# A change to a kernel

A Trainium2 kernel in Tile. Each change is traced through the code before it is run; then its result is given, and at the end why.

## The inputs

From the reference program:

~~~python
D_MODEL = 2048
BATCH = 1
SEQ = 256
DEPTH = 2
N_MIXERS = 2
BLOCK = 128
NEG_INF = -1e30
RMS_EPS = 1e-6
FOX_HEAD_DIM = 64
FOX_HEADS = D_MODEL // FOX_HEAD_DIM
FOX_WIDTH = FOX_HEADS * FOX_HEAD_DIM
FOX_IN = 4 * FOX_WIDTH + FOX_HEADS
SWA_HEAD_DIM = 64
SWA_Q_HEADS = D_MODEL // SWA_HEAD_DIM
SWA_KV_HEADS = SWA_Q_HEADS // 8
SWA_GROUP = SWA_Q_HEADS // SWA_KV_HEADS
SWA_WINDOW = 128
SWA_WIDTH = SWA_Q_HEADS * SWA_HEAD_DIM
SWA_KV_WIDTH = SWA_KV_HEADS * SWA_HEAD_DIM
SWA_IN = 2 * SWA_WIDTH + 2 * SWA_KV_WIDTH
ROPE_THETA = 500000.0
ROT_DIM = SWA_HEAD_DIM // 4
N_FOX_LAYERS = (DEPTH + 1) // 2
N_SWA_LAYERS = DEPTH // 2
kernel_name = "fox_swa_sink_interleaved_gated_hybrid"
_drawn_inputs = setup_inputs
def setup_inputs(seed: int = 0) -> dict:
    key = jax.random.key(seed)
    ks = jax.random.split(key, 10)
    x = jax.random.normal(ks[0], (BATCH, SEQ, D_MODEL), jnp.float32)
    norm_g = 1.0 + 0.02 * jax.random.normal(ks[1], (DEPTH, D_MODEL), jnp.float32)
    fox_w_in = jax.random.normal(ks[2], (N_FOX_LAYERS, D_MODEL, FOX_IN), jnp.float32) * D_MODEL ** -0.5
    fox_b_f = (jnp.linspace(1.0, 6.0, FOX_HEADS, dtype=jnp.float32)[None, :]
               + 0.1 * jax.random.normal(ks[3], (N_FOX_LAYERS, FOX_HEADS), jnp.float32))
    fox_w_out = jax.random.normal(ks[4], (N_FOX_LAYERS, FOX_WIDTH, D_MODEL), jnp.float32) * FOX_WIDTH ** -0.5
    swa_w_in = jax.random.normal(ks[5], (N_SWA_LAYERS, D_MODEL, SWA_IN), jnp.float32) * D_MODEL ** -0.5
    swa_sinks = 0.5 * jax.random.normal(ks[6], (N_SWA_LAYERS, SWA_Q_HEADS), jnp.float32)
    swa_w_out = jax.random.normal(ks[7], (N_SWA_LAYERS, SWA_WIDTH, D_MODEL), jnp.float32) * SWA_WIDTH ** -0.5
    final_g = 1.0 + 0.02 * jax.random.normal(ks[8], (D_MODEL,), jnp.float32)
    return {"x": x, "norm_g": norm_g, "fox_w_in": fox_w_in, "fox_b_f": fox_b_f,
            "fox_w_out": fox_w_out, "swa_w_in": swa_w_in, "swa_sinks": swa_sinks,
            "swa_w_out": swa_w_out, "final_g": final_g}
def setup_inputs(seed=0):
    import zlib
    import numpy as np
    out = dict(_drawn_inputs(seed))
    spreads = {}
    factors = {'norm_g': 6.62, 'swa_sinks': 60.662, 'final_g': 8.166}
    for name, (base, spread) in spreads.items():
        noise = np.random.default_rng([zlib.crc32(name.encode()), seed]).standard_normal(out[name].shape)
        drawn = base * np.exp(spread * noise) if base else spread * noise
        out[name] = __import__('jax').numpy.asarray(drawn.astype(out[name].dtype))
    for name, factor in factors.items():
        out[name] = (out[name] * factor).astype(out[name].dtype)
    return out
~~~

## The kernel

This version passes the check below. Parts that the changes do not touch are left out, as marked.

~~~python
from contextlib import ExitStack
import numpy as np
import concourse.bass as bass
import concourse.tile as tile
from concourse import mybir
from concourse.masks import make_identity
from concourse._compat import with_exitstack
F32 = mybir.dt.float32
F32R = mybir.dt.float32r
AF = mybir.ActivationFunctionType
ALU = mybir.AluOpType
AX = mybir.AxisListType
P = 128
S = 256
D = 2048
KT = D // P
H = 32
HD = 64
KVH = 4
ROT = 16
EPS = 1e-6
HP = 200
WARM = 7
V_PARTS = (1, (1, 1), 1, 2, 2, (3, 3), 2)
QK_PARTS = (1, (1, 1), 1, 2, 2, 4, 4)
NORM0 = 74
FORGET = 8
FORGOT = 20
SINK = 8
BIAS = 14
SCALE_DUE = 8
FOX_DUE = ((18, 46), (50, 76), 106)
FOX_ODD = ((18, 46), (50, 76), 116)
FOX_FIRST = ((58, 94, 12, 32), (74, 108), 124)
FOX_NEXT = ((26, 54), (56, 86), 116)
SWA_DUE = ((29, 53), (48, 70), 80)
SECOND = 10
HALVES = 2
QBUFS = 1
KBUFS = 1
WBUFS = 5
LOOK = WBUFS - 2
NEG = -1e30
LOWEST = -3.4e38
SCALE = HD ** -0.5
@with_exitstack
def trunk(
# ... lines 48 to 50 left out
    g_d: bass.AP,
    bf_d: bass.AP,
    vf_d: bass.AP,
    fox_in_d: bass.AP,
# ... lines 55 to 62 left out
):
    nc = tc.nc
    def mm(*args, **kw):
        tc.keep_in_program_order(nc.tensor.matmul(*args, **kw))
    def transpose(out, in_, ident):
        tc.keep_in_program_order(nc.tensor.transpose(out, in_, ident))
    cpool = ctx.enter_context(tc.tile_pool(name="const", bufs=1))
    g_sb = cpool.tile([P, 3, KT], F32, name="g_sb")
    nc.scalar.dma_start(out=g_sb, in_=g_d)
    big = ctx.enter_context(tc.tile_pool(name="big", bufs=1))
    wpool = ctx.enter_context(tc.tile_pool(name="weights", bufs=WBUFS))
    work = ctx.enter_context(tc.tile_pool(name="work", bufs=2))
    dram = ctx.enter_context(tc.tile_pool(name="dram", bufs=1, space=bass.MemoryType.DRAM))
    ps_acc = ctx.enter_context(tc.tile_pool(name="ps_acc", bufs=2, space=bass.MemoryType.PSUM))
    ps_s = ctx.enter_context(tc.tile_pool(name="ps_s", bufs=1, space=bass.MemoryType.PSUM))
    ps_t = ctx.enter_context(tc.tile_pool(name="ps_t", bufs=2, space=bass.MemoryType.PSUM))
    xs = big.tile([P, KT, 2, S], F32R, name="xs")
    ys = big.tile([P, KT, 2, S], F32R, name="ys")
    xT = big.tile([P, KT, S], F32, name="xT")
    nc.scalar.preload_act_table_set("natural_log_exp_and_others")
    clock = [0]
    due = {}
    def after(steps, fn):
        due.setdefault(clock[0] + max(steps, 1), []).append(fn)
    def tick():
        clock[0] += 1
        for fn in due.pop(clock[0], ()):
            with tc.high_priority(HP):
                fn()
    bf_sb = cpool.tile([H, 1], F32, name="bf_sb")
    nc.gpsimd.dma_start(out=bf_sb, in_=bf_d)
    ones = cpool.tile([P, P], F32, name="ones")
    nc.vector.memset(ones, 1.0)
    warm = ps_s.tile([P, 2, 512], F32, tag="S", name="warm")[:, 0, :]
    for _ in range(WARM):
        mm(warm[:, 0:P], ones, ones, start=True, stop=True)
    def fill_where_not(ap, pattern, base, mult):
        return nc.gpsimd.affine_select(
            out=ap, in_=ap, compare_op=ALU.is_ge, fill=NEG, base=base,
            pattern=pattern, channel_multiplier=mult,
        )
    def inv_rms(sums, name, columns, ps):
        for i, a in enumerate(sums):
            mm(ps[:, 0:S], ones, a, start=i == 0, stop=i == len(sums) - 1)
        n = S
# ... lines 108 to 115 left out
        v = cpool.tile([P, S + 2], F32, tag="rms_v", name=f"v_{name}")[:, 0:n]
        nc.vector.tensor_scalar(v, ps[:, 0:n], 1.0 / D, EPS, op0=ALU.mult, op1=ALU.add)
        r = cpool.tile([P, S + 2], F32, tag="rms_r", name=f"r_{name}", bufs=2)[:, 0:n]
        nc.scalar.activation(r, v, AF.Ln)
        nc.scalar.activation(r, r, AF.Exp, scale=-0.5)
        t = cpool.tile([P, S + 2], F32, tag="rms_t", name=f"t_{name}")[:, 0:n]
# ... lines 122 to 125 left out
    def split_x(kt, layer):
        g = g_sb[:, layer, kt : kt + 1]
        nc.scalar.activation(xs[:, kt, 0, :], xT[:, kt, :], AF.Copy, scale=g)
        nc.vector.scalar_tensor_tensor(
            out=xs[:, kt, 1, :], in0=xT[:, kt, :], scalar=g, in1=xs[:, kt, 0, :].bitcast(F32),
            op0=ALU.mult, op1=ALU.subtract,
        )
    class Unit:
        def __init__(self, pieces, kind, consume, n=256, acts=None, halves=True, stages=(), acc=None, apart=None):
            self.kind, self.consume, self.n, self.halves = kind, consume, n, halves
            self.stages, self.acc = stages, acc or (ps_acc, "acc")
            self.apart = apart
            self.acts = xs if acts is None else acts
            self.parts, kt = [], 0
            for src, sizes in pieces:
                off = 0
                for s in sizes:
                    self.parts.append((src, off, sum(sizes), kt, s))
                    off += s
                    kt += s
            assert kt == KT
            self.ps = [None, None]
    loaded = {}
    state = {}
    def load(unit, p):
        src, off, total, kt0, s = unit.parts[p]
        n = unit.n
        if off == 0:
            given = unit.stages[p] if p < len(unit.stages) else None
            if given is None:
                raw = wpool.tile([P, 2048], F32, tag="wraw", name="wraw", bufs=3)
            else:
                pool, tag, size, bufs = given
                raw = pool.tile([P, size], F32, tag=tag, name="wraw", bufs=bufs)
            raw = raw[:, 0 : total * n]
            if isinstance(src, tuple):
                raw = raw.rearrange("p (g k n) -> p g k n", g=2, k=total)
                for g in range(2):
                    nc.sync.dma_start(out=raw[:, g], in_=src[g])
                raw = raw.rearrange("p g k n -> p k g n")
            else:
                raw = raw.rearrange("p (k n) -> p k n", n=n)
                nc.sync.dma_start(out=raw, in_=src)
            unit.raw = raw
        raw = unit.raw[:, off : off + s, :]
        w = wpool.tile([P, 2048], F32R, tag="w", name="w")
        w = w[:, 0 : 2 * s * n].rearrange("p (k h n) -> p k h n", h=2, n=n)
        high, low = w[:, :, 0, :], w[:, :, 1, :]
        if isinstance(src, tuple):
            high, low = (a.rearrange("p k (g n) -> p k g n", g=2) for a in (high, low))
        state["split"] = nc.scalar.copy(high, raw)
        nc.vector.tensor_tensor(out=low, in0=raw, in1=high.bitcast(F32), op=ALU.subtract)
        loaded[unit, p] = w
    def block(unit, p, c):
        _, _, _, kt0, s = unit.parts[p]
        w, a = loaded[unit, p], unit.acts
        if p == 0 and (c == 0 or unit.apart):
            pool, tag, banks = unit.apart if c == 1 else (*unit.acc, 2)
            ps = pool.tile([P, banks, 512], F32, tag=tag, name="acc")
            if unit.apart:
                unit.ps[c] = ps[:, 0, :]
            else:
                unit.ps, unit.both = [ps[:, i, :] for i in range(2)], ps
        n = unit.n if unit.kind == "tok" else S
        both, ps = unit.ps[c], unit.ps[c][:, 0:n]
        cs = slice(c * P, (c + 1) * P)
        def operands(i):
            kt = kt0 + i
            if unit.kind == "tok":
                return a[:, kt, 0, cs], a[:, kt, 1, cs], w[:, i]
            return w[:, i, 0, cs], w[:, i, 1, cs], a[:, kt]
        first, last = kt0 == 0, kt0 + s == KT
        ops = [operands(i) for i in range(s)]
        if unit.halves:
            for i, (sh, _, mv) in enumerate(ops):
                mm(both, sh, mv.rearrange("p h n -> p (h n)"), start=first and i == 0, stop=False)
                if i % 2:
                    tick()
            if s % 2:
                tick()
            for i, (_, sl, mv) in enumerate(ops):
                mm(ps, sl, mv[:, 0, :], start=False, stop=last and i == s - 1)
                if i % 2:
                    tick()
        elif n == 512:
            for i, (sh, sl, mv) in enumerate(ops):
                mm(ps, sh, mv[:, 0, :], start=first and i == 0, stop=False)
                mm(ps, sh, mv[:, 1, :], start=False, stop=False)
                tick()
                mm(ps, sl, mv[:, 0, :], start=False, stop=last and i == s - 1)
                tick()
        else:
            for i, (sh, sl, mv) in enumerate(ops):
                mm(ps, sh, mv[:, 0, :], start=first and i == 0, stop=False)
                mm(ps, sl, mv[:, 0, :], start=False, stop=False)
            for i, (sh, _, mv) in enumerate(ops):
                mm(ps, sh, mv[:, 1, :], start=False, stop=last and i == s - 1)
                tick()
        if p == len(unit.parts) - 1:
            if unit.apart:
                unit.consume(c, both)
            elif c == 1 and unit.kind == "tok":
                for i in range(2):
                    unit.consume(i, unit.ps[i])
            elif c == 1:
                unit.consume(unit.both)
    def low_half(ps):
        s = work.tile([P, 2, S], F32, tag="half", name="half", bufs=HALVES)
        nc.scalar.copy(s, ps[:, :, S : 2 * S])
        return s
    def each(row):
        return row.unsqueeze(1).to_broadcast([P, 2, S])
    def whole(src, kind, consume, **kw):
        return Unit([(src[q], [4, 4]) for q in range(2)], kind, consume, **kw)
    def silu(z):
        e = work.tile([P, 2, S], F32, tag="gate_e", name="gate_e", bufs=1)[:, 0 : z.shape[1], :]
        nc.scalar.activation(e, z, AF.Abs)
        nc.scalar.activation(e, e, AF.Exp, scale=-1.0)
        nc.scalar.activation(e, e, AF.Ln, bias=1.0)
        nc.vector.scalar_tensor_tensor(
            out=e, in0=z, scalar=0.0, in1=e, op0=ALU.min, op1=ALU.subtract
        )
        nc.scalar.activation(e, e, AF.Exp)
        nc.vector.tensor_mul(z, z, e)
    def gate_consumer(get_r, group):
        def consume(ps):
            g = group.gt = work.tile([P, 2, S], F32, tag="gt", name="gt", bufs=3)
            nc.vector.tensor_add(g, ps[:, :, 0:S], low_half(ps))
            nc.vector.tensor_mul(g, g, each(get_r()[:, 0:S]))
            silu(g)
        return consume
    BLK = ((slice(0, P), 0), (slice(P, 3 * P), 1))
    def exps(st, nm):
        l = work.tile([P, 2, 2], F32, tag="l", name="l")
        for hh in range(2):
            for rng, qb in BLK:
                nc.scalar.activation(
                    st[:, hh, rng], st[:, hh, rng], AF.Exp,
                    bias=nm[:, qb, hh : hh + 1], accum_out=l[:, qb, hh : hh + 1],
                )
        return l
    def normalise(st, l):
        rl = work.tile([P, 2, 2], F32, tag="rl", name="rl")
        nc.vector.reciprocal(rl, l)
        for hh in range(2):
            for rng, qb in BLK:
                nc.vector.tensor_scalar_mul(st[:, hh, rng], st[:, hh, rng], rl[:, qb, hh : hh + 1])
    TOP, BOTTOM = slice(0, HD), slice(HD, P)
    def stack_q(t):
        q2 = work.tile([P, 2, 2, S], F32R, tag="q2", name="q2", bufs=QBUFS)
        for hh, (w, other) in enumerate(((TOP, BOTTOM), (BOTTOM, TOP))):
            nc.scalar.copy(q2[w, :, hh, :], t[w])
            nc.vector.tensor_sub(q2[other, :, hh, :], t[w], q2[w, :, hh, :].bitcast(F32))
        return [q2[:, j] for j in range(2)]
    class Pair:
        def __init__(self, j, operands, scale, soft, prepare):
            self.j, self.operands, self.scale, self.soft = j, operands, scale, soft
            self.prepare = prepare
        def early(self):
            self.bias = self.prepare()
        def product(self, out, hh, qb, keys):
            q2, kk = self.operands()
            mm(out, q2[:, hh, qb * P : (qb + 1) * P], kk[hh][:, :, 0:keys], start=True, stop=True)
        def reduce(self, high, hh, rng, qb):
            st = self.st[:, hh, rng]
            nc.vector.tensor_tensor_reduce(
                out=st, in0=high, in1=st, scale=self.scale, scalar=LOWEST,
                op0=ALU.add, op1=ALU.max, accum_out=self.mx[:, qb, hh : hh + 1],
            )
        def s(self):
            self.st = work.tile([P, 2, 3 * P], F32, tag="st", name="st")
            self.mx = work.tile([P, 2, 2], F32, tag="mx", name="mx")
            rng, qb = BLK[1]
            ps = ps_s.tile([P, 2, 512], F32, tag="S", name="ps_s")
            for hh in range(2):
                self.product(ps[:, hh], hh, qb, S)
            nc.vector.tensor_add(self.st[:, :, rng], ps[:, :, S:], self.bias[:, :, rng])
            for hh in range(2):
                self.reduce(ps[:, hh, 0:S], hh, rng, qb)
            after(self.second, self.s_first)
        def s_first(self):
            rng, qb = BLK[0]
            ps = ps_s.tile([P, 2, 512], F32, tag="S", name="ps_s")[:, 0, :]
            ps = ps.rearrange("p (h a k) -> p h a k", h=2, k=P)
            for hh in range(2):
                self.product(ps[:, hh], hh, qb, P)
            nc.vector.tensor_add(self.st[:, :, rng], ps[:, :, 1, :], self.bias[:, :, rng])
            for hh in range(2):
                self.reduce(ps[:, hh, 0, :], hh, rng, qb)
            self.soft(self.st, self.mx)
        def t(self, hh, group):
            pt = ps_t.tile([P, 512], F32, tag="T", name="pt")
            for b in range(3):
                transpose(pt[:, b * P : (b + 1) * P], self.st[:, hh, b * P : (b + 1) * P], ident)
            if self.j == 0:
                pool, tag = group.pts_home
                group.pts[hh] = pool.tile([P, 2, 3 * P], F32, tag=f"{tag}{hh}", name="pts", bufs=1)
            nc.scalar.copy(group.pts[hh][:, self.j, :], pt[:, 0 : 3 * P])
        def later(self, group, s, t, second=SECOND, bias=BIAS):
            self.second = second
            after(s - bias, self.early)
            after(s, self.s)
            after(t, lambda: self.t(0, group))
            after(t + 4, lambda: self.t(1, group))
    class JointPair(Pair):
        def s(self):
            self.st = work.tile([P, 2, 3 * P], F32, tag="st", name="st")
            self.mx = work.tile([P, 2, 2], F32, tag="mx", name="mx")
            ps = ps_s.tile([P, 2, 512], F32, tag="S", name="ps_s2")
# ... lines 335 to 344 left out
            (rng0, _), (rng1, _) = BLK
            nc.vector.tensor_add(self.st[:, :, rng0], first[:, :, 1, :], self.bias[:, :, rng0])
            for hh in range(2):
                self.reduce(first[:, hh, 0, :], hh, rng0, 0)
            for hh in range(2):
                nc.vector.tensor_tensor_reduce(
                    out=self.st[:, hh, rng1], in0=ps[:, hh, 0:S], in1=self.bias[:, hh, rng1],
                    scale=self.scale, scalar=LOWEST, op0=ALU.add, op1=ALU.max,
                    accum_out=self.mx[:, 1, hh : hh + 1],
                )
            self.soft(self.st, self.mx)
    class Group:
        pts_home = work, "pts"
        def attend(self, kt, due, shared):
            self.pts = [None, None]
            self.kt = kt
            for j, steps in enumerate(due[0:2]):
                self.pair(j).later(self, *steps)
            if shared is not None:
                after(due[2], lambda: self.values(shared))
        def values(self, groups):
            psys = []
            for G in groups or [self]:
                psy = ps_t.tile([P, 512], F32, tag="T", name="psy")
                psys.append(psy)
                for js in [slice(0, 2)] if groups else [slice(j, j + 1) for j in range(2)]:
                    for hh in range(2):
                        o = psy[hh * HD : (hh + 1) * HD, :].rearrange("p (j n) -> p j n", j=2)[:, js, :]
                        p = G.pts[hh][:, js, :]
                        v = [G.v_of(js.start, b, hh) for b in range(2)]
                        mm(o, v[0], p[:, :, 0:S], start=True, stop=False)
                        mm(o[:, :, P:S], v[1], p[:, :, S : 3 * P], start=False, stop=True)
            for G, psy in zip(groups or [self], psys):
                y = G.gt
                out = ys[:, G.kt : G.kt + 2]
                nc.vector.tensor_mul(y, psy.rearrange("p (j n) -> p j n", j=2), y)
                nc.scalar.copy(out[:, :, 0, :], y)
                nc.vector.tensor_sub(out[:, :, 1, :], y, out[:, :, 0, :].bitcast(F32))
    fox_scope = tc.tile_pool(name="fox", bufs=2)
    fox = fox_scope.__enter__()
    r0 = lambda: state["r0"]
    negc_d = dram.tile([H, 3 * P], F32, name="negc_d")
    cq = fox.tile([P, 2, H], F32, name="cq", bufs=1)
    once = fox.tile([P, 2, 3 * P], F32, tag="bc", name="once").rearrange("p a b -> p (a b)")
    ones_row, z, a = (once[0:H, i * S : (i + 1) * S] for i in range(3))
    nc.gpsimd.memset(ones_row, 1.0)
    def forget(zt):
        pt = ps_t.tile([P, 512], F32, tag="T", name="pt_z")
# ... lines 393 to 397 left out
        nc.scalar.activation(a, a, AF.Ln, bias=1.0)
        nc.vector.scalar_tensor_tensor(out=z, in0=z, scalar=0.0, in1=a, op0=ALU.min, op1=ALU.subtract)
        c = fox.tile([H, S], F32, name="c", bufs=1)
# ... lines 401 to 404 left out
        def back():
            pt = ps_t.tile([P, 512], F32, tag="T", name="pt_c")
            for th in range(2):
                transpose(pt[:, th * H : (th + 1) * H], c[:, th * P : (th + 1) * P], ident[0:H, 0:H])
            state["forgot"] = True
            nc.vector.tensor_copy(cq, pt[:, 0 : 2 * H].rearrange("p (t h) -> p t h", t=2))
        after(FORGOT, back)
    def scaled(out, ps, scale):
        nc.scalar.activation(out, ps[:, 0:256], AF.Copy, scale=scale)
        nc.vector.scalar_tensor_tensor(
            out=out, in0=ps[:, 256:512], scalar=scale, in1=out, op0=ALU.mult, op1=ALU.add
        )
    class FoxGroup(Group):
        def __init__(self, g):
            self.g = g
        def q(self, ps):
            t = fox.tile([P, 2, S], F32, tag="q", name="q", bufs=1)
            nc.vector.tensor_add(t, ps[:, :, 0:S], low_half(ps))
            nc.vector.tensor_mul(t, t, each(state["r08"][:, 0:S]))
            self.qT = stack_q(t)
        def k(self, ps):
            t = fox.tile([P, 2, S], F32, tag="k", name="k", bufs=1)
            nc.vector.tensor_add(t, ps[:, :, 0:S], low_half(ps))
            nc.vector.tensor_mul(t, t, each(r0()[:, 0:S]))
            kk = self.kT = fox.tile([P, 2, 2, 2, S], F32R, tag="kk", name="kk", bufs=KBUFS)
# ... lines 430 to 437 left out
        def v_pair(self, other):
            def consume(c, ps):
                if c == 0:
                    self.vt = fox.tile([P, 2, 512], F32, tag="vg", name="vg", bufs=1)
                    self.vg, other.vg = [None, None], [None, None]
                nc.scalar.mul(self.vt[:, c, :], ps, r0()[:, S + c : S + c + 1])
                self.vg[c], other.vg[c] = (self.vt[:, c, i * 256 : (i + 1) * 256] for i in range(2))
            return consume
        def v(self, c, ps):
            if c == 0:
                self.vt = fox.tile([P, 2, 512], F32, tag="vg", name="vg", bufs=1)
# ... lines 449 to 458 left out
        def pair(self, j):
            h0 = 4 * self.g + 2 * j
            def bias():
                assert "forgot" in state
                bc = fox.tile([P, 2, 3 * P], F32, tag="bc", name="bc")
                nc.gpsimd.dma_start(out=bc, in_=negc_d[h0 : h0 + 2, :].partition_broadcast(P))
                for hh in range(2):
                    diagonal = bc[:, hh, :].rearrange("p (b k) -> p b k", k=P)[:, 0:3:2, :]
                    filled = fill_where_not(diagonal, [[0, 2], [-1, P]], 0, 1)
                if h0 == SINK:
                    with tc.issue_after(filled.ins):
                        nc.gpsimd.dma_start(out=state["sink"], in_=sink_d.partition_broadcast(P))
                return bc
            def soft(st, mx):
                c2 = cq[:, :, h0 : h0 + 2]
                nc.vector.tensor_add(mx, mx, c2)
                nc.vector.tensor_sub(mx, c2, mx)
                normalise(st, exps(st, mx))
            def operands():
                return self.qT[j], (self.kT[:, j, 0], self.kT[:, j, 1])
            return Pair(j, operands, 1.0, soft, bias)
        def v_of(self, j, b, hh):
            return self.vg[b][:, (2 * j + hh) * HD : (2 * j + hh + 1) * HD]
    def cut(source, sizes):
        sizes = [list(n) if isinstance(n, tuple) else [n] for n in sizes]
        ends = np.cumsum([sum(n) for n in sizes]).tolist()
        return [(source(b - sum(n), b), n) for b, n in zip(ends, sizes)]
    units = []
    groups = [FoxGroup(g) for g in range(8)]
    for g, G in enumerate(groups):
        if g == 0:
            half, gt, st = (work, "half", 2 * S, HALVES), (work, "gt", 2 * S, 3), (work, "st", 6 * P, 2)
            uv = Unit(
                cut(lambda a, b: vf_d[:, a:b], V_PARTS), "tok", G.v, n=256 + H, halves=False, apart=(ps_t, "T", 1),
                stages=(
                    (work, "pts0", 6 * P, 1), (work, "pts1", 6 * P, 1), None, st, st, (fox, "bc", 6 * P, 2),
                ),
            )
            uq, uk = (
                Unit(
                    cut(lambda a, b, w=fox_in_d[i, 0]: w[a // 8][:, a % 8 : a % 8 + b - a], QK_PARTS),
                    "wgt", consume, stages=(half, (fox, own, 2 * S, 1), None, gt) + more, acc=acc,
                )
                for i, own, consume, more, acc in (
                    (0, "q", G.q, (gt,), None), (1, "k", G.k, ((fox, "vg", 4 * S, 1),), (ps_s, "S")),
                )
            )
            units += [uv, uq, uk, whole(fox_in_d[3, g], "wgt", gate_consumer(r0, G))]
            continue
        uq = whole(fox_in_d[0, g], "wgt", G.q)
        uk = whole(fox_in_d[1, g], "wgt", G.k)
        ug = whole(fox_in_d[3, g], "wgt", gate_consumer(r0, G))
        if g == 7:
            units += [uq, uk, ug, whole(fox_in_d[2, g], "tok", G.v)]
        elif g % 2:
            pieces = [
                (tuple(fox_in_d[2, i, q // 2, :, q % 2 * 4 : q % 2 * 4 + 4, :] for i in (g, g + 1)), [2, 2])
                for q in range(4)
            ]
            units += [uq, uk, Unit(pieces, "tok", G.v_pair(groups[g + 1]), n=512, halves=False), ug]
        else:
            units += [uq, uk, ug]
    def out_units(src, done):
        def consumer(u):
            def consume(ps):
                x = xT[:, 2 * u : 2 * u + 2, :]
                nc.vector.tensor_add(x, low_half(ps), x)
                nc.vector.tensor_add(x, ps[:, :, 0:S], x)
                for c in range(2):
                    done(2 * u + c)
            return consume
        first = [
            Unit(
                [(src[u, 0], [4, 4]), (src[u, 1][:, 0:4, :], [4]), (src[u, 1][:, 4:8, :], [4])],
                "wgt", consumer(u), acts=ys, acc=(ps_s, "S") if u == 2 else None,
            )
            for u in range(3)
        ]
        return first + [whole(src[u], "wgt", consumer(u), acts=ys) for u in range(3, 8)]
    def square_into(sums, m):
        s = work.tile([P, 2, S], F32, tag="half", name="sq", bufs=HALVES)[:, 0, :]
        nc.scalar.activation(s, xT[:, m, :], AF.Square)
        if m == 0:
            acc = cpool.tile([P, S], F32, tag="ssq", name="acc", bufs=2)
            sums.append(acc)
            nc.gpsimd.tensor_copy(acc, s)
        else:
            nc.gpsimd.tensor_add(sums[0], sums[0], s)
    sums1, sums2 = [], []
    swa = None
    def to_layer1(m):
        split_x(m, 1)
        square_into(sums1, m)
        if m == KT - 1:
            def norm():
                nonlocal swa
                fox_scope.__exit__(None, None, None)
                swa = ctx.enter_context(tc.tile_pool(name="swa", bufs=2))
                state["r1"] = r = inv_rms(
                    sums1, "n1", True, ps_s.tile([P, 2, 512], F32, tag="S", name="ps_n1")[:, 0, :]
                )
                rope = swa.tile([P, 2, S], F32, name="rope_c", bufs=1)
                nc.sync.dma_start(out=rope, in_=rope_d)
                nc.vector.tensor_mul(rope, rope, r[:, 0:S].unsqueeze(1).to_broadcast([P, 2, S]))
                state["rr"] = rope
                after(20, tail_residual)
            after(16, norm)
    FM = KT - 2
    tail = {}
    def tail_residual():
        pt = ps_t.tile([P, 512], F32, tag="T", name="pt_r")
        for th in range(2):
            for j in range(2):
                o = (2 * th + j) * P
                transpose(pt[:, o : o + P], xT[:, FM + j, th * P : (th + 1) * P], ident)
        tail["x"] = swa.tile([P, 2, 2 * P], F32, name="tail_x", bufs=1)
        nc.scalar.copy(tail["x"], pt.rearrange("p (t f) -> p t f", t=2))
    def to_end(m):
        square_into(sums2, m)
        nc.scalar.mul(xT[:, m, :], xT[:, m, :], g_sb[:, 2, m : m + 1])
        if m == FM - 1:
            tail["g"] = work.tile([P, 2, S], F32, tag="gate_e", name="tail_g", bufs=1)[:, 0, :]
            nc.sync.dma_start(out=tail["g"], in_=tail_g_d.partition_broadcast(P))
            def columns():
                ps = ps_s.tile([P, 2, 512], F32, tag="S", name="ps_cols")[:, 0, :]
                for th in range(2):
                    mm(
                        ps[:, th : th + 1], sums2[0][:, th * P : (th + 1) * P], ones[:, 0:1],
                        start=True, stop=True,
                    )
                tail["ss"] = work.tile([P, 2], F32, tag="mx", name="tail_ss")
                nc.vector.tensor_scalar(
                    tail["ss"], ps[:, 0:2], 1.0 / D, EPS, op0=ALU.mult, op1=ALU.add
                )
            after(16, columns)
    def finish(th, ps):
        t = slice(th * P, (th + 1) * P)
        x = tail["x"][:, th, :]
        nc.vector.tensor_add(x, ps[:, 0 : 2 * P], x)
        rest = work.tile([P, 2, 3 * P], F32, tag="st", name="rest").rearrange("p a b -> p (a b)")
        xg, sq, diag = rest[:, 0:S], rest[:, S : 2 * S], rest[:, 2 * S : 2 * S + P]
        ss, v, r, w = (work.tile([P, 1], F32, tag=f"tail{i}", name=f"tail{i}") for i in range(4))
        nc.vector.tensor_tensor_reduce(
            out=sq, in0=x, in1=x, scale=1.0, scalar=0.0, op0=ALU.mult, op1=ALU.add, accum_out=ss
        )
        nc.vector.tensor_scalar(
            v, ss, 1.0 / D, tail["ss"][:, th : th + 1], op0=ALU.mult, op1=ALU.add
        )
        nc.scalar.activation(r, ss, AF.Ln, scale=1.0 / D, bias=tail["ss"][:, th : th + 1])
        nc.scalar.activation(r, r, AF.Exp, scale=-0.5)
        nc.vector.scalar_tensor_tensor(out=w, in0=r, scalar=-0.5, in1=r, op0=ALU.mult, op1=ALU.mult)
        nc.vector.tensor_scalar(w, w, v, 1.5, op0=ALU.mult, op1=ALU.add)
        nc.vector.tensor_scalar(diag, ident, r, w, op0=ALU.mult, op1=ALU.mult)
        nc.vector.tensor_mul(r, r, w)
        nc.vector.tensor_mul(xg, x, tail["g"])
        def scale():
            rows = ps_s.tile([P, 2, 512], F32, tag="S", name="rows")[:, 0, :]
            mm(rows[:, 0:P], ones, diag, start=True, stop=True)
            nc.scalar.mul(xg, xg, r)
            nc.scalar.dma_start(out=tail_d[th], in_=xg)
            scaled = wpool.tile([P, 2048], F32, tag="wraw", name="scaled", bufs=3)
            scaled = scaled[:, 0 : FM * P].rearrange("p (m t) -> p m t", t=P)
            m0 = 0
            for i, n in enumerate((3, 4, 4, 2, 1)):
                m1 = m0 + n
                nc.vector.tensor_mul(
                    scaled[:, m0:m1, :], xT[:, m0:m1, t],
                    rows[:, 0:P].unsqueeze(1).to_broadcast([P, n, P]),
                )
                eng = (nc.sync, nc.scalar)[i % 2]
                eng.dma_start(out=out_d[th, :, m0:m1, :], in_=scaled[:, m0:m1, :])
                m0 = m1
        if th == 0:
            after(SCALE_DUE, scale)
        else:
            scale()
    fox_units = units
    first_out = out_units(fox_out_d, to_layer1)
    r1 = lambda: state["r1"]
    hr = ROT // 2
    PARTNER = [i ^ hr if i < ROT else i for i in range(32)]
    def rotate(ps):
        rr = state["rr"]
        t = swa.tile([P, 2, S], F32, tag="rot_t", name="rot_t", bufs=1)
        nc.vector.tensor_add(t, ps[:, :, 0:S], low_half(ps))
        u = swa.tile([P, 2, S], F32, tag="rot", name="rot", bufs=1)
        nc.vector.stream_shuffle(
            u.rearrange("p c s -> p (c s)"), t.rearrange("p c s -> p (c s)"), PARTNER
        )
        nc.vector.tensor_mul(t, t, each(rr[:, 0, :]))
        nc.vector.tensor_mul(u, u, each(rr[:, 1, :]))
        return t, u
    def swa_k(ps):
        kk = state["kk"] = swa.tile([P, KVH, 2, S], F32R, name="kk", bufs=1)
        t, u = rotate(ps)
        for c in range(2):
            ks = work.tile([P, 2, S], F32, tag="gt", name="ks", bufs=3)
            nc.vector.tensor_add(ks[TOP, 0, :], t[TOP, c], u[TOP, c])
            nc.vector.tensor_add(ks[BOTTOM, 1, :], t[BOTTOM, c], u[BOTTOM, c])
            nc.scalar.copy(ks[BOTTOM, 0, :], ks[TOP, 0, :])
            nc.scalar.copy(ks[TOP, 1, :], ks[BOTTOM, 1, :])
            out = kk[:, 2 * c : 2 * c + 2]
            nc.scalar.copy(out[:, :, 0, :], ks)
            nc.vector.tensor_sub(out[:, :, 1, :], ks, out[:, :, 0, :].bitcast(F32))
    def swa_v(c, ps):
        if c == 0:
            state["vs"] = swa.tile([P, 2, 256], F32, name="vs", bufs=1)
        scaled(state["vs"][:, c, :], ps, r1()[:, S + c : S + c + 1])
    class SwaGroup(Group):
        def __init__(self, u):
            self.u = u
        def q(self, ps):
            if self.u % 2:
                self.pts_home = swa, "pts_odd"
            t, u = rotate(ps)
            nc.vector.tensor_add(t, t, u)
            self.qT = stack_q(t)
            self.attend(2 * self.u, SWA_DUE, (self.other, self) if self.u % 2 else None)
        def pair(self, j):
            h0 = 4 * self.u + 2 * j
            kv = self.u // 2
            def soft(st, mx):
                sk = sink[:, h0 : h0 + 2].unsqueeze(1).to_broadcast([P, 2, 2])
                nc.vector.tensor_tensor(out=mx, in0=mx, in1=sk, op=ALU.max)
                nc.vector.tensor_scalar_mul(mx, mx, -1.0)
                es = work.tile([P, 2, 2], F32, tag="es", name="es")
                nc.vector.tensor_add(es, mx, sk)
                nc.scalar.activation(es, es, AF.Exp)
                l = exps(st, mx)
                nc.vector.tensor_add(l, l, es)
                normalise(st, l)
            def operands():
                kk = state["kk"][:, kv]
                return self.qT[j], (kk, kk)
            mask = smask.unsqueeze(1).to_broadcast([P, 2, 3 * P])
            return JointPair(j, operands, SCALE, soft, lambda: mask)
        def v_of(self, j, b, hh):
            kv = self.u // 2
            return state["vs"][:, b, kv * HD : (kv + 1) * HD]
    swa_units = [whole(swa_in_d[8], "wgt", swa_k), whole(swa_in_d[9], "tok", swa_v)]
    swa_groups = [SwaGroup(u) for u in range(8)]
    for u, G in enumerate(swa_groups):
        G.other = swa_groups[u - u % 2]
        swa_units.append(whole(swa_in_d[u], "wgt", G.q))
        swa_units.append(whole(swa_in_d[10 + u], "wgt", gate_consumer(r1, G)))
    last_out = out_units(swa_out_d, to_end)
    last_out[7] = whole(
        swa_out_d[7], "tok", finish, acts=ys, halves=False, apart=(ps_acc, "acc", 2)
    )
    XP = [(0, 1), (1, 3), (3, 4), (4, 6), (6, 8), (8, 12), (12, 16)]
    PLAN = (
# ... lines 710 to 712 left out
    def load_x(q):
        a, b = XP[q]
        nc.sync.dma_start(out=xT[:, a:b, :], in_=xt_d[:, a:b, :])
    ssq0 = work.tile([P, 2, S], F32, tag="gate_e", name="ssq0", bufs=1)
    def square_x(j):
        x2 = xT[:, 2 * j : 2 * j + 2, :]
        if j == 0:
            nc.scalar.activation(ssq0, x2, AF.Square)
            return
        sq = work.tile([P, 2, S], F32, tag="gt", name="sq", bufs=3)
        nc.scalar.activation(sq, x2, AF.Square)
        nc.vector.tensor_add(ssq0, ssq0, sq)
        if j == 7:
            nc.vector.tensor_add(ssq0[:, 0, :], ssq0[:, 0, :], ssq0[:, 1, :])
    def norm0():
        state["r0"] = r = inv_rms(
            [ssq0[:, 0, :]], "n0", True, ps_t.tile([P, 512], F32, tag="T", name="ps_n0")
        )
        r08 = cpool.tile([P, S], F32, name="r08")
        nc.vector.tensor_scalar_mul(r08, r[:, 0:S], SCALE)
        state["r08"] = r08
    def in_turn(units):
        return [(u, p) for u in units for p in range(len(u.parts))]
    def out_stream(units):
        early = [(u, p) for u in units[0:3] for p in range(3)] + [(u, 3) for u in units[0:3]]
        return early + in_turn(units[3:])
    v0, q0, k0 = fox_units[0:3]
    start = [(u, p) for p in range(4) for u in (v0, q0, k0)]
    start += [(q0, 4), (k0, 4), (v0, 4), (q0, 5), (k0, 5), (v0, 5)]
    start += [(q0, 6), (v0, 6), (v0, 7), (k0, 6), (q0, 7), (v0, 8), (k0, 7)]
    stream = (
        start + in_turn(fox_units[3:]) + out_stream(first_out) + in_turn(swa_units) + out_stream(last_out)
    )
    fetched = [0]
    def fetch(upto):
        while fetched[0] < min(upto, len(stream)):
            load(*stream[fetched[0]])
            fetched[0] += 1
    after(NORM0, norm0)
    for what, n in ((step[0], int(step[1:])) for step in PLAN.split()):
        if what == "x":
            load_x(n)
        elif what == "s":
            split_x(n, 0)
        elif what == "q":
            with tc.issue_after(state["split"].ins):
                square_x(n)
        else:
            fetch(n)
    ident = cpool.tile([P, P], F32, name="ident")
    make_identity(nc, ident)
    smask = cpool.tile([P, 3 * P], F32, name="smask")
    nc.gpsimd.memset(smask, 0.0)
    fill_where_not(smask[:, 0:P], [[-1, P]], 0, 1)
    fill_where_not(smask[:, P : 2 * P], [[1, P]], -1, -1)
    fill_where_not(smask[:, 2 * P : 3 * P], [[-1, P]], 0, 1)
    sink = cpool.tile([P, H], F32, name="sink")
    state["sink"] = sink
    prev = None
    for i, (u, p) in enumerate(stream):
        fetch(i + 1 + LOOK)
        if u is last_out[7]:
            if p == 0:
                block(*prev, 1)
            block(u, p, 0)
            continue
        block(u, p, 0)
        if prev is not None:
            block(*prev, 1)
        prev = (u, p)
    for p in range(len(last_out[7].parts)):
        block(last_out[7], p, 1)
def _units(w, n, per):
    k, cols = w.shape
    w = w.reshape(k // P // per, per, P, cols // n, n)
    return np.ascontiguousarray(w.transpose(3, 0, 2, 1, 4))
def _rope():
    half = ROT // 2
    inv = (np.float32(500000.0) ** (-np.arange(half, dtype=np.float32) / np.float32(half))).astype(np.float32)
    ang = inv[:, None] * np.arange(S, dtype=np.float32)[None, :]
    cos, sin = np.cos(ang), np.sin(ang)
    t = np.zeros((2, 2, HD, S), np.float32)
    t[0] = 1.0
    t[0, :, :half], t[0, :, half:ROT] = cos, cos
    t[1, :, :half], t[1, :, half:ROT] = -sin, sin
    return np.ascontiguousarray(t.reshape(2, P, S).transpose(1, 0, 2))
# ... lines 799 to 805 left out
    fox = _units(win[:, : 4 * D], 256, 8)
# ... lines 807 to 820 left out
def kernel(**inputs):
# ... lines 822 to 827 left out
    for name, a in _layout(**inputs).items():
        arrays[f"in_{name}_dram"] = a
        args.append(nc.dram_tensor(f"in_{name}_dram", a.shape, _mybir.dt.from_np(a.dtype), kind="ExternalInput").ap())
    for i, shape in enumerate(((2, P, KT - 2, P), (2, P, 2 * P))):
        args.append(nc.dram_tensor(f"out_{i}_dram", shape, F32, kind="ExternalOutput").ap())
# ... lines 833 to 839 left out
~~~

## The check

Each version is built for the chip and then run in the instruction-level simulator with its race detector on. The run must end, and the outputs must be finite and agree with the reference within bounds. A version can fail by a data race, a semaphore race, a deadlock, NaN or inf, wrong values, a read of memory that it has not written, or a refusal by the build. The simulator fills memory that was never written with NaN and refuses most reads of bytes that still belong to an earlier tile. Tile gives a tile its slot at its first write; tiles of one tag take their slots in the order in which the code first writes them, while other ready work may be reordered; a deadlock over slots is found when the kernel is built.

## Change 1, to the kernel above

~~~diff
--- before.py
+++ after.py
@@ -29,16 +29,16 @@
 SINK = 8
 BIAS = 14
 SCALE_DUE = 8
-FOX_DUE = ((18, 46), (50, 76), 106)
-FOX_ODD = ((18, 46), (50, 76), 116)
-FOX_FIRST = ((58, 94, 12, 32), (74, 108), 124)
+FOX_DUE = ((18, 48), (50, 81), 110)
+FOX_ODD = ((18, 48), (50, 81), 118)
+FOX_FIRST = ((58, 94, 14, 32), (75, 109), 125)
 FOX_NEXT = ((26, 54), (56, 86), 116)
-SWA_DUE = ((29, 53), (48, 70), 80)
+SWA_DUE = ((31, 59), (49, 76), 87)
 SECOND = 10
 HALVES = 2
 QBUFS = 1
 KBUFS = 1
-WBUFS = 5
+WBUFS = 6
 LOOK = WBUFS - 2
 NEG = -1e30
 LOWEST = -3.4e38
@@ -79,7 +79,6 @@
     xs = big.tile([P, KT, 2, S], F32R, name="xs")
     ys = big.tile([P, KT, 2, S], F32R, name="ys")
     xT = big.tile([P, KT, S], F32, name="xT")
-    nc.scalar.preload_act_table_set("natural_log_exp_and_others")
     clock = [0]
     due = {}
     def after(steps, fn):
@@ -89,8 +88,6 @@
         for fn in due.pop(clock[0], ()):
             with tc.high_priority(HP):
                 fn()
-    bf_sb = cpool.tile([H, 1], F32, name="bf_sb")
-    nc.gpsimd.dma_start(out=bf_sb, in_=bf_d)
     ones = cpool.tile([P, P], F32, name="ones")
     nc.vector.memset(ones, 1.0)
     warm = ps_s.tile([P, 2, 512], F32, tag="S", name="warm")[:, 0, :]
@@ -147,10 +144,12 @@
             self.ps = [None, None]
     loaded = {}
     state = {}
-    def load(unit, p):
-        src, off, total, kt0, s = unit.parts[p]
+    asked = set()
+    def ask(unit, p, eng):
+        src, off, total, _, _ = unit.parts[p]
         n = unit.n
-        if off == 0:
+        if off == 0 and (unit, p) not in asked:
+            asked.add((unit, p))
             given = unit.stages[p] if p < len(unit.stages) else None
             if given is None:
                 raw = wpool.tile([P, 2048], F32, tag="wraw", name="wraw", bufs=3)
@@ -161,12 +160,16 @@
             if isinstance(src, tuple):
                 raw = raw.rearrange("p (g k n) -> p g k n", g=2, k=total)
                 for g in range(2):
-                    nc.sync.dma_start(out=raw[:, g], in_=src[g])
+                    eng.dma_start(out=raw[:, g], in_=src[g])
                 raw = raw.rearrange("p g k n -> p k g n")
             else:
                 raw = raw.rearrange("p (k n) -> p k n", n=n)
-                nc.sync.dma_start(out=raw, in_=src)
+                eng.dma_start(out=raw, in_=src)
             unit.raw = raw
+    def load(unit, p):
+        src, off, _, _, s = unit.parts[p]
+        n = unit.n
+        ask(unit, p, nc.sync)
         raw = unit.raw[:, off : off + s, :]
         w = wpool.tile([P, 2048], F32R, tag="w", name="w")
         w = w[:, 0 : 2 * s * n].rearrange("p (k h n) -> p k h n", h=2, n=n)
@@ -196,6 +199,22 @@
             return w[:, i, 0, cs], w[:, i, 1, cs], a[:, kt]
         first, last = kt0 == 0, kt0 + s == KT
         ops = [operands(i) for i in range(s)]
+        def done():
+            if p < len(unit.parts) - 1:
+                return
+            if unit.apart:
+                unit.consume(c, both)
+            elif c == 1 and unit.kind == "tok":
+                for i in range(2):
+                    unit.consume(i, unit.ps[i])
+            elif c == 1:
+                unit.consume(unit.both)
+        def narrow():
+            for i, (_, sl, mv) in enumerate(ops):
+                mm(ps, sl, mv[:, 0, :], start=False, stop=last and i == s - 1)
+                if i % 2:
+                    tick()
+            done()
         if unit.halves:
             for i, (sh, _, mv) in enumerate(ops):
                 mm(both, sh, mv.rearrange("p h n -> p (h n)"), start=first and i == 0, stop=False)
@@ -203,11 +222,8 @@
                     tick()
             if s % 2:
                 tick()
-            for i, (_, sl, mv) in enumerate(ops):
-                mm(ps, sl, mv[:, 0, :], start=False, stop=last and i == s - 1)
-                if i % 2:
-                    tick()
-        elif n == 512:
+            return narrow
+        if n == 512:
             for i, (sh, sl, mv) in enumerate(ops):
                 mm(ps, sh, mv[:, 0, :], start=first and i == 0, stop=False)
                 mm(ps, sh, mv[:, 1, :], start=False, stop=False)
@@ -221,14 +237,8 @@
             for i, (sh, _, mv) in enumerate(ops):
                 mm(ps, sh, mv[:, 1, :], start=False, stop=last and i == s - 1)
                 tick()
-        if p == len(unit.parts) - 1:
-            if unit.apart:
-                unit.consume(c, both)
-            elif c == 1 and unit.kind == "tok":
-                for i in range(2):
-                    unit.consume(i, unit.ps[i])
-            elif c == 1:
-                unit.consume(unit.both)
+        done()
+        return lambda: None
     def low_half(ps):
         s = work.tile([P, 2, S], F32, tag="half", name="half", bufs=HALVES)
         nc.scalar.copy(s, ps[:, :, S : 2 * S])
@@ -270,6 +280,15 @@
         for hh in range(2):
             for rng, qb in BLK:
                 nc.vector.tensor_scalar_mul(st[:, hh, rng], st[:, hh, rng], rl[:, qb, hh : hh + 1])
+    def fold(st, l):
+        rl = work.tile([P, 2, 2], F32, tag="rl", name="rl")
+        nc.vector.reciprocal(rl, l)
+        first, second, third = (st[:, :, i * P : (i + 1) * P] for i in range(3))
+        for hh in range(2):
+            nc.scalar.mul(first[:, hh], first[:, hh], rl[:, 0, hh : hh + 1])
+        nc.vector.tensor_add(second, second, third)
+        for hh in range(2):
+            nc.scalar.mul(second[:, hh], second[:, hh], rl[:, 1, hh : hh + 1])
     TOP, BOTTOM = slice(0, HD), slice(HD, P)
     def stack_q(t):
         q2 = work.tile([P, 2, 2, S], F32R, tag="q2", name="q2", bufs=QBUFS)
@@ -317,10 +336,7 @@
             pt = ps_t.tile([P, 512], F32, tag="T", name="pt")
             for b in range(3):
                 transpose(pt[:, b * P : (b + 1) * P], self.st[:, hh, b * P : (b + 1) * P], ident)
-            if self.j == 0:
-                pool, tag = group.pts_home
-                group.pts[hh] = pool.tile([P, 2, 3 * P], F32, tag=f"{tag}{hh}", name="pts", bufs=1)
-            nc.scalar.copy(group.pts[hh][:, self.j, :], pt[:, 0 : 3 * P])
+            nc.scalar.copy(group.new_pts(self.j, hh)[:, hh, self.j, :], pt[:, 0 : 3 * P])
         def later(self, group, s, t, second=SECOND, bias=BIAS):
             self.second = second
             after(s - bias, self.early)
@@ -353,10 +369,30 @@
                     accum_out=self.mx[:, 1, hh : hh + 1],
                 )
             self.soft(self.st, self.mx)
+        def later(self, group, s, t):
+            after(s, self.s)
+            after(t, lambda: self.both_t(group))
+        def both_t(self, group):
+            pt = ps_t.tile([P, 512], F32, tag="T", name="pt_w")
+            pt = pt.rearrange("p (h b k) -> p h b k", h=2, b=2)
+            for hh in range(2):
+                for b in range(2):
+                    transpose(pt[:, hh, b, :], self.st[:, hh, b * P : (b + 1) * P], ident)
+            pts = group.new_pts(self.j, 0)[:, :, self.j, :]
+            nc.scalar.copy(pts[:, :, 0:P], pt[:, :, 0, :])
+            nc.vector.tensor_mul(
+                pts[:, :, P:].rearrange("p h (b k) -> p h b k", b=2),
+                pt[:, :, 1, :].unsqueeze(2).to_broadcast([P, 2, 2, P]),
+                apart.unsqueeze(1).to_broadcast([P, 2, 2, P]),
+            )
     class Group:
         pts_home = work, "pts"
+        def new_pts(self, j, hh):
+            if j == hh == 0:
+                pool, tag = self.pts_home
+                self.pts = pool.tile([P, 2, 2, 3 * P], F32, tag=tag, name="pts", bufs=1)
+            return self.pts
         def attend(self, kt, due, shared):
-            self.pts = [None, None]
             self.kt = kt
             for j, steps in enumerate(due[0:2]):
                 self.pair(j).later(self, *steps)
@@ -370,7 +406,7 @@
                 for js in [slice(0, 2)] if groups else [slice(j, j + 1) for j in range(2)]:
                     for hh in range(2):
                         o = psy[hh * HD : (hh + 1) * HD, :].rearrange("p (j n) -> p j n", j=2)[:, js, :]
-                        p = G.pts[hh][:, js, :]
+                        p = G.pts[:, hh, js, :]
                         v = [G.v_of(js.start, b, hh) for b in range(2)]
                         mm(o, v[0], p[:, :, 0:S], start=True, stop=False)
                         mm(o[:, :, P:S], v[1], p[:, :, S : 3 * P], start=False, stop=True)
@@ -491,7 +527,7 @@
             uv = Unit(
                 cut(lambda a, b: vf_d[:, a:b], V_PARTS), "tok", G.v, n=256 + H, halves=False, apart=(ps_t, "T", 1),
                 stages=(
-                    (work, "pts0", 6 * P, 1), (work, "pts1", 6 * P, 1), None, st, st, (fox, "bc", 6 * P, 2),
+                    (work, "q2", 4 * S, QBUFS), (work, "pts", 12 * P, 1), None, st, st, (fox, "bc", 6 * P, 2),
                 ),
             )
             uq, uk = (
@@ -508,6 +544,7 @@
         uq = whole(fox_in_d[0, g], "wgt", G.q)
         uk = whole(fox_in_d[1, g], "wgt", G.k)
         ug = whole(fox_in_d[3, g], "wgt", gate_consumer(r0, G))
+        G.units = [uq, uk, ug]
         if g == 7:
             units += [uq, uk, ug, whole(fox_in_d[2, g], "tok", G.v)]
         elif g % 2:
@@ -596,7 +633,7 @@
         x = tail["x"][:, th, :]
         nc.vector.tensor_add(x, ps[:, 0 : 2 * P], x)
         rest = work.tile([P, 2, 3 * P], F32, tag="st", name="rest").rearrange("p a b -> p (a b)")
-        xg, sq, diag = rest[:, 0:S], rest[:, S : 2 * S], rest[:, 2 * S : 2 * S + P]
+        xg, sq = rest[:, 0:S], rest[:, S : 2 * S]
         ss, v, r, w = (work.tile([P, 1], F32, tag=f"tail{i}", name=f"tail{i}") for i in range(4))
         nc.vector.tensor_tensor_reduce(
             out=sq, in0=x, in1=x, scale=1.0, scalar=0.0, op0=ALU.mult, op1=ALU.add, accum_out=ss
@@ -608,18 +645,17 @@
         nc.scalar.activation(r, r, AF.Exp, scale=-0.5)
         nc.vector.scalar_tensor_tensor(out=w, in0=r, scalar=-0.5, in1=r, op0=ALU.mult, op1=ALU.mult)
         nc.vector.tensor_scalar(w, w, v, 1.5, op0=ALU.mult, op1=ALU.add)
-        nc.vector.tensor_scalar(diag, ident, r, w, op0=ALU.mult, op1=ALU.mult)
         nc.vector.tensor_mul(r, r, w)
         nc.vector.tensor_mul(xg, x, tail["g"])
         def scale():
             rows = ps_s.tile([P, 2, 512], F32, tag="S", name="rows")[:, 0, :]
-            mm(rows[:, 0:P], ones, diag, start=True, stop=True)
+            mm(rows[:, 0:P], r.to_broadcast([P, P]), ident, start=True, stop=True)
             nc.scalar.mul(xg, xg, r)
             nc.scalar.dma_start(out=tail_d[th], in_=xg)
             scaled = wpool.tile([P, 2048], F32, tag="wraw", name="scaled", bufs=3)
             scaled = scaled[:, 0 : FM * P].rearrange("p (m t) -> p m t", t=P)
             m0 = 0
-            for i, n in enumerate((3, 4, 4, 2, 1)):
+            for i, n in enumerate((2, 4, 4, 4)):
                 m1 = m0 + n
                 nc.vector.tensor_mul(
                     scaled[:, m0:m1, :], xT[:, m0:m1, t],
@@ -686,12 +722,13 @@
                 nc.scalar.activation(es, es, AF.Exp)
                 l = exps(st, mx)
                 nc.vector.tensor_add(l, l, es)
-                normalise(st, l)
+                fold(st, l)
             def operands():
                 kk = state["kk"][:, kv]
                 return self.qT[j], (kk, kk)
-            mask = smask.unsqueeze(1).to_broadcast([P, 2, 3 * P])
-            return JointPair(j, operands, SCALE, soft, lambda: mask)
+            pair = JointPair(j, operands, SCALE, soft, None)
+            pair.bias = smask.unsqueeze(1).to_broadcast([P, 2, 3 * P])
+            return pair
         def v_of(self, j, b, hh):
             kv = self.u // 2
             return state["vs"][:, b, kv * HD : (kv + 1) * HD]
@@ -748,6 +785,8 @@
         while fetched[0] < min(upto, len(stream)):
             load(*stream[fetched[0]])
             fetched[0] += 1
+    ask(q0, 0, nc.scalar)
+    nc.scalar.preload_act_table_set("natural_log_exp_and_others")
     after(NORM0, norm0)
     for what, n in ((step[0], int(step[1:])) for step in PLAN.split()):
         if what == "x":
@@ -759,6 +798,8 @@
                 square_x(n)
         else:
             fetch(n)
+    bf_sb = cpool.tile([H, 1], F32, name="bf_sb")
+    nc.gpsimd.dma_start(out=bf_sb, in_=bf_d)
     ident = cpool.tile([P, P], F32, name="ident")
     make_identity(nc, ident)
     smask = cpool.tile([P, 3 * P], F32, name="smask")
@@ -766,22 +807,34 @@
     fill_where_not(smask[:, 0:P], [[-1, P]], 0, 1)
     fill_where_not(smask[:, P : 2 * P], [[1, P]], -1, -1)
     fill_where_not(smask[:, 2 * P : 3 * P], [[-1, P]], 0, 1)
+    apart = cpool.tile([P, 2, P], F32, name="apart")
+    nc.gpsimd.memset(apart, 1.0)
+    for b, (base, pattern, mult) in enumerate(((-1, -1, 1), (0, 1, -1))):
+        nc.gpsimd.affine_select(
+            out=apart[:, b, :], in_=apart[:, b, :], compare_op=ALU.is_ge, fill=0.0, base=base,
+            pattern=[[pattern, P]], channel_multiplier=mult,
+        )
     sink = cpool.tile([P, H], F32, name="sink")
     state["sink"] = sink
+    quiet = set(fox_units[fox_units.index(groups[2].units[0]):] + first_out[3:] + last_out[3:7])
     prev = None
     for i, (u, p) in enumerate(stream):
         fetch(i + 1 + LOOK)
         if u is last_out[7]:
             if p == 0:
-                block(*prev, 1)
-            block(u, p, 0)
+                block(*prev, 1)()
+            block(u, p, 0)()
             continue
-        block(u, p, 0)
+        narrow = block(u, p, 0)
+        if u not in quiet:
+            narrow()
         if prev is not None:
-            block(*prev, 1)
+            block(*prev, 1)()
+        if u in quiet:
+            narrow()
         prev = (u, p)
     for p in range(len(last_out[7].parts)):
-        block(last_out[7], p, 1)
+        block(last_out[7], p, 1)()
 def _units(w, n, per):
     k, cols = w.shape
     w = w.reshape(k // P // per, per, P, cols // n, n)
~~~

### Trace

1. The diff, hunk by hunk.
 - Due constants change; `WBUFS` 5 to 6, so `LOOK` 3 to 4 and tag "w" gains a slot.
 - The activation table preload and `bf_sb` with its DMA move later.
 - `load` splits into `ask` (stage tile and DMA, engine given) and `load`.
 - `block` returns `narrow` for `halves` units; `done` holds the consume calls.
 - `fold` is new, on "rl" and `st`.
 - `t` writes `new_pts`; `JointPair.later` and `both_t` are new; "pts0"/"pts1" become one [P,2,2,3P] tile.
 - `values` indexes `G.pts[:, hh, js, :]`.
 - `uv` stages go to "q2" and "pts".
 - `G.units` is new.
 - `finish` drops `diag` and broadcasts `r`; the cuts are (2,4,4,4).
 - SWA uses `fold` and sets `pair.bias`.
 - `ask(q0, 0, nc.scalar)` precedes the preload.
 - `apart` is a new const tile; `quiet` reorders the main loop.

2. Does "w" rotate safely with six slots? At trip i, `fetch(i + 1 + LOOK)` loads through i+4, unless the PLAN loop's `fetch(n)` calls have already loaded further. Live tiles are i-1 to i+4, which is six. Loading i+4 needs the slot of i-2, last read by `block(*prev, 1)()` in trip i-1. At the end `min(upto, len(stream))` stops it. The rotation itself is sound.

3. Does `ask` lose or repeat a load? `ask(q0, 0, nc.scalar)` sets `q0.raw` and adds (q0,0). The later `load(q0, 0)` skips the DMA and reads the same `unit.raw`. A part with nonzero `off` skips it also. The "half" order stays q0 then k0. Stage sizes: V part 0 is 288 floats in a 1024-float "q2" slot; part 1 is 576 in a 1536-float "pts" slot. This closes.

4. Can `narrow` break an accumulation? For a quiet unit, trip p issues wide (p,0), then all of (p-1,1), then narrow (p,0). The two columns use `unit.ps[0]` and `unit.ps[1]`, separate banks. Bank 0 sees wide p, narrow p, wide p+1; `start` is on the first wide matmul only and `stop` is on the last narrow one. At p=0 the previous unit's c=1 goes to another acc tile, and "acc" has two slots. Non-`halves` branches call `done()` once and return a no-op. `last_out[7]` is outside `quiet`. Consumers run once.

5. Is `fold` right numerically? smask keeps k>q in `second` and q>=k in `third`; masked entries exponentiate to zero. The sum is therefore reversible. After transposition the partition is k and the free index is q. `apart[:,0]` has k-q-1>=0, and `apart[:,1]` has q-k>=0. The multiply restores both blocks at columns P:2P and 2P:3P, as `values` reads them. `pt` is 2·2·128 = 512 floats, one bank; the multiply has one PSUM input. Every pts column is written: 0:P by the copy, P:3P by the multiply. The probabilities hold.

6. Does a merged pts tile clash with its reader? `new_pts(0, 0)` allocates first in both classes. In SWA a group is 64 ticks: q 32, gate 32. The odd attend is T, its values T+87; the next even pts write is T+64+59 = T+123. For fox the shortest group is 96 ticks: values +110 against pts +96+48 = +144. In SWA, `st` has two slots: pair 0 of the next group writes at 95, pair 0 read at 59. These orders close.

7. Are ys written before the output unit reads them? After SWA group 7 attends at T, three gate trips (24 ticks) and nine early trips (72) precede part 3 at T+96; values run at T+87. This closes.

8. Is `r.to_broadcast([P, P])` right as the stationary operand? The sum over k of r[k]·ident[k,n] gives r[n] on every row, with r already multiplied by w. The old diag summed to the same. The cuts 2+4+4+4 = 14 = FM.

9. Who writes the moved names? `bf_sb` and `apart` are defined before the stream loop, and `forget` and `both_t` run only from ticks in it. The preload still precedes the PLAN activations. Nothing is open here.

10. Does SBUF still hold everything? In bytes per partition, while the "swa" pool is open:
 - big: xs 32768, ys 32768, xT 16384, total 81920.
 - weights: w 6·8192 = 49152, wraw 3·8192 = 24576, total 73728.
 - work: half 4096, gate_e 2048, gt 6144, q2 4096, st 6144, pts 6144, total 28672, plus some 500 of small tiles.
 - swa: rope 2048, rot_t 2048, rot 2048, kk 8192, vs 2048, tail_x 2048, pts_odd 6144, total 24576.
 - const: g_sb 192, ones 512, rms_v 1032, rms_r 2064, rms_t 1032, ident 512, smask 1536, sink 128, ssq 2048, r08 1024, apart 1024, bf_sb 4, total 11108.
 
 The sum is about 220500.

11. What is the limit? The Trainium skill (SBUF) gives 224 KiB active per partition and about 208 KiB, 212992 bytes, after the DMA-descriptor scratch. Kernel DMAs on `nc.gpsimd` use that scratch. The earlier version is 8192 + 1024 less, about 211300, which fits with some 1700 to spare, so the count agrees with the passing code. The new version exceeds 212992 by about 7500.

12. Does any hunk give space back? Two 3072-byte pts tiles became one of 6144, and `diag` was a slice of "st". "fox" and "swa" are never open together: `fox_scope.__exit__` precedes "swa". Nothing returns 7.5 KiB. Lines of `kernel` that create `nc` are left out, so a smaller scratch there cannot be excluded.

13. Weighing: the dataflow, slots and arithmetic close; the riskiest new access, the `both_t` multiply into pts, is closed by `apart`. The extra 8 KiB "w" slot overruns the usable partition on every schedule, before any run. The forecast is a refusal by the build for lack of space, with the usable limit as the remaining doubt.

Verdict before the run: the build refuses it (chance of passing: 39 in 100).

### Result

The version was refused by the build.

~~~text
ValueError: Not enough space for pool "fox" with 23.25 kb per partition, max_allocated=0 in MemoryType.SB. There was 16.375 kb per partition left
  Pool allocated at kernel.py:420
  line 887, in kernel: trunk(tc, *args)
~~~

## Trying a fix

Steps 10 to 13 found it: `WBUFS = 6` adds an 8 KiB "w" slot. The message's pool "fox" wants 23.25 kb where 16.375 kb is left, 6.875 short. Five slots leave 24.375 kb, which also holds the 24 KiB "swa" pool; `LOOK` follows.

~~~diff
--- before.py
+++ after.py
@@ -39,5 +39,5 @@
 QBUFS = 1
 KBUFS = 1
-WBUFS = 6
+WBUFS = 5
 LOOK = WBUFS - 2
 NEG = -1e30
~~~

"fox" then fits with 1.125 KiB spare and "swa" with 0.375 KiB. Trip i holds "w" tiles i-1 to i+3, five slots, and the slot of i-2 is last read in trip i-1, so `narrow` stays safe. The risk is what the refusal hid: the shifted due times, whose group 0 attend call is left out, the merged "pts" tile, and the broadcast `r` as stationary operand. The orders counted from printed lines close. Chance of passing: 82 in 100.

The patched version passed the check.

The run confirms that "fox" and "swa" both fit with five "w" slots, and that the due times, the merged "pts" tile and the broadcast `r` pass together; no run tested one alone, and the patched version was not run on a chip. The patch cures the overrun. It gives up the sixth slot and the prefetch of four. Tag "wraw", with its two `bufs=3` lines, is another place for 8 KiB, untried.

## Why change 1 failed

A pool's slots are held in every partition for as long as the pool is open, and a pool opened later gets only what is left. The limit is the usable SBUF that step 11 takes from the Trainium skill. `wpool` stays open throughout, so its extra slot counts against "fox" and "swa" alike. Before the change five slots left room for either, and closing `fox_scope` before "swa" opens kept the two from adding up.

On a chip. The build refuses this version, so no program exists and nothing reaches a chip.

The trace in hindsight. The forecast was right, and steps 10 and 11 decided it. They summed the "swa" phase; the build stopped sooner, at "fox", a pool that step 10 never totalled. With 16.375 KiB left, "swa" would also have lacked 24 − 16.375 = 7.625 KiB, 7808 bytes, close to the sum's overrun of about 7500. Step 12's doubt about a smaller scratch in the left-out `kernel` lines is settled by the refusal. Step 9 rests partly on unprinted lines: the call of `forget` is not shown. The patched version's pass bears out the outcome of steps 3 to 9 together; the six-slot rotation of step 2 was never run.

To carry over. When a change raises a buffer count in a pool that stays open, multiply the number of added slots by the bytes of one slot, and compare the product with what each pool opened later can spare, the first one included; here one 8 KiB slot exceeded what "fox" could spare.
